# A change to a kernel

A Trainium2 kernel in raw Bass. Each change is traced through the code before it is run; then its result is given, and at the end why.

## The inputs

From the reference program:

~~~python
D_MODEL = 1024
BATCH = 1
SEQ = 256
DEPTH = 1
HEAD_DIM = 64
N_DIFF_HEADS = D_MODEL // 2 // (2 * HEAD_DIM)
DIFF_WIDTH = N_DIFF_HEADS * 2 * HEAD_DIM
N_DIL_HEADS = D_MODEL // 2 // HEAD_DIM
DIL_WIDTH = N_DIL_HEADS * HEAD_DIM
MIX_WIDTH = DIFF_WIDTH + DIL_WIDTH
DIL_PATTERNS = ((128, 1), (512, 4), (2048, 16))
N_BUCKETS = 32
REL_MAX_DIST = 1024
Q_BLOCK = 128
N_EXPERTS = 16
EC_K = 2
D_FF = 256 * ((8 * D_MODEL // 3 + 255) // 256)
NORM_EPS = 1e-6
SUBLN_EPS = 1e-5
NEG = -1e30
DEPTH_2 = 2
GRID_W = 64
CTX_LEN = 256
N_MIXERS = 3
ROPE_THETA = 10000.0
LN_EPS = 1e-5
RMS_EPS = 1e-6
D_FF_2 = 4 * D_MODEL
MLA_HEADS = 8
MLA_Q_RANK = 512
MLA_KV_RANK = 256
MLA_NOPE = 128
MLA_ROPE = 64
MLA_V = 128
NA_HEADS = 16
NA_HEAD_DIM = D_MODEL // NA_HEADS
NA_WIN_ROWS = 8
NA_WIN_COLS = 16
GQA_HEAD_DIM = 128
GQA_Q_HEADS = D_MODEL // GQA_HEAD_DIM
GQA_KV_HEADS = GQA_Q_HEADS // 4
GQA_GROUP = GQA_Q_HEADS // GQA_KV_HEADS
_drawn_inputs = setup_inputs
def setup_inputs(seed=0):
    out = dict(first_inputs(seed))
    for name, value in second_inputs(seed + 1).items():
        if name != "x":
            out[name + "_2"] = value
    return out
def setup_inputs(seed=0):
    import zlib
    import numpy as np
    out = dict(_drawn_inputs(seed))
    spreads = {}
    factors = {'lam_q1': 3.134,
     'lam_q2': 8.0,
     'subln_g': 4.225,
     'norm2_g': 3.586,
     'norm_f_g': 2.85,
     'mla_q_norm_2': 8.0,
     'mla_kv_norm_2': 8.0,
     'na_b_qkv_2': 8.0,
     'na_rpb_2': 8.0}
    for name, (base, spread) in spreads.items():
        noise = np.random.default_rng([zlib.crc32(name.encode()), seed]).standard_normal(out[name].shape)
        drawn = base * np.exp(spread * noise) if base else spread * noise
        out[name] = __import__('jax').numpy.asarray(drawn.astype(out[name].dtype))
    for name, factor in factors.items():
        out[name] = (out[name] * factor).astype(out[name].dtype)
    return out
~~~

## The kernel

This version passes the check below. Parts that the changes do not touch are left out, as marked.

~~~python
from contextlib import ExitStack
import numpy as np
import concourse.bass as bass
from concourse import mybir
F32 = mybir.dt.float32
ALU = mybir.AluOpType
ACT = mybir.ActivationFunctionType
AX = mybir.AxisListType
P = 128
D = 1024
KC = D // P
S = 256
NT = S // P
HD = 64
# ... lines 15 to 29 left out
SLOTS, SLOT = 8, 3072
REL = 2 * S - 1
WIN = 3 * P
ADA_W = N_IN // 8
# ... lines 34 to 40 stand in the diff
    cst[:, C_FLIP:C_FLIP + P] = np.eye(P)[::-1]
    c = np.arange(GRID_W)
# ... lines 43 to 62 left out
class Steps:
    def __init__(self, sem, names):
        self.sem, self.names, self.done = sem, list(names), 0
    def __call__(self, name):
        assert self.names[self.done] == name, (self.names[self.done], name)
        self.done += 1
        return 1
    def at(self, name):
        return self.names.index(name) + 1
class Count:
    def __init__(self, sem):
        self.sem, self.n = sem, 0
    def take(self, k):
        self.n += k
        return self.n - k
class Job:
    def __init__(self, mms, evac, on, last_of=()):
        self.mms, self.evac, self.on, self.last_of = mms, evac, on, last_of
def build(nc, A):
    ctx = ExitStack()
    with nc.Block(no_gpsimd_drain=True) as block, ctx:
        def sem(name):
            return ctx.enter_context(nc.semaphore(name))
        def sb(name, shape, on=None):
            return (on or ctx).enter_context(nc.sbuf_tensor(name, [P] + list(shape), F32))
# ... lines 88 to 94 stand in the diff
        zeros = sb("zeros", [P])
        cx = sb("cx", [NT, D])
# ... lines 97 to 101 left out
        ident = cst[:, C_ID:C_ID + P]
        flip = cst[:, C_FLIP:C_FLIP + P]
        slot_loaded = [sem(f"slot{i}_loaded") for i in range(SLOTS)]
        job_done = Count(sem("job_done"))
        job_act = Count(sem("job_act_evac"))
        job_dve = Count(sem("job_dve_evac"))
# ... lines 108 to 113 left out
        out_done = Count(sem("out_done"))
        ada_done = Count(sem("ada_done"))
        mlp_used = Count(sem("mlp_piece_used"))
        relu_done = Count(sem("relu_done"))
        square_done = Count(sem("square_done"))
        pieces = []
        released = {}
# ... lines 121 to 129 left out
        class Loop:
            def __init__(self, srcs, turns):
                assert len(srcs) % SLOTS == 0
                self.srcs, self.turns, self.n0, self.used = srcs, turns, len(pieces), {}
                for i in range(len(srcs) * turns):
                    if i < SLOTS:
                        plan(*srcs[i](0))
                    else:
                        loads[len(pieces) % SLOTS] += 1
                        arrival[len(pieces)] = 16 * loads[len(pieces) % SLOTS]
                        pieces.append(None)
            def arrived(self, pe, m, i):
                pe.wait_ge(slot_loaded[(self.n0 + i) % SLOTS], m * (16 * len(self.srcs) // SLOTS) + arrival[self.n0 + i])
                return self.n0 + i
# ... lines 144 to 169 left out
        def slot(n, cols):
            return ring[:, n % SLOTS, 0:cols]
        def feed(sp, limit=None):
            while fed[0] < len(pieces) and (limit is None or fed[0] < limit):
# ... lines 174 to 176 left out
                if n >= SLOTS:
                    sp.wait_ge(*released[n - SLOTS])
# ... lines 179 to 182 left out
                sp.dma_start(dst, src).then_inc(slot_loaded[n % SLOTS], 16)
                fed[0] += 1
        def arrived(pe, n):
            pe.wait_ge(slot_loaded[n % SLOTS], arrival[n])
        class Run:
            def __init__(self, jobs, banks=(0, 1, 2, 3)):
                self.jobs, self.banks = jobs, banks
                self.base = job_done.take(len(jobs))
                self.pos, self.count = [], {"act": 0, "dve": 0}
                self.first = {"act": job_act.take(sum(j.on == "act" for j in jobs)),
                              "dve": job_dve.take(sum(j.on == "dve" for j in jobs))}
                for j in jobs:
                    self.count[j.on] += 1
                    self.pos.append(self.count[j.on])
            def out_of(self, eng, i):
                j = self.jobs[i]
                s = job_act if j.on == "act" else job_dve
                eng.wait_ge(s.sem, self.first[j.on] + self.pos[i])
            def finished(self, eng):
                for on, s in (("act", job_act), ("dve", job_dve)):
                    if self.count[on]:
                        eng.wait_ge(s.sem, self.first[on] + self.count[on])
            def pe(self, pe):
                seen = set()
                for i, j in enumerate(self.jobs):
# ... lines 208 to 210 left out
                    for (rows, lo, hi), lhsT, rhs, start, stop, tr, piece in j.mms:
# ... lines 212 to 216 left out
                        else:
                            last = nc.tensor.matmul(bank[0:rows, lo:hi], lhsT, rhs, start=start, stop=stop)
# ... lines 219 to 226 stand in the diff
                        j.evac(ps[:, self.banks[i % len(self.banks)], :]).then_inc(s.sem, 1)
        class Pass(Run):
            def __init__(self, jobs, banks, per, used=None):
                super().__init__(jobs, banks)
                self.per, self.used = per, used
            def part(self, i):
                w = 512 // self.per
                return ps[:, self.banks[i // self.per], w * (i % self.per):w * (i % self.per) + w]
            def pe(self, pe, free=None):
                depth = len(self.jobs[0].mms)
                for k in range(depth):
                    for i, j in enumerate(self.jobs):
# ... lines 239 to 245 left out
                        if k == depth - 1:
                            last.then_inc(job_done.sem, 1)
                    if self.used is not None:
                        if k < depth - 1:
                            last.then_inc(self.used, 1)
                            released[piece] = (self.used, k + 1)
                        else:
                            released[piece] = (job_done.sem, self.base + len(self.jobs))
            def ev(self, eng, on):
                for i, j in enumerate(self.jobs):
# ... lines 256 to 261 stand in the diff
        def to_dve(out, scale=None, bias=None, cols=None):
            def go(bank):
# ... lines 264 to 272 left out
        def turn(i, out, scale=None, bias=None, cols=None):
            if i % 2 == 0:
                return to_act(out, 1.0 if scale is None else scale, 0.0 if bias is None else bias, cols), "act"
            return to_dve(out, scale, bias, cols), "dve"
        def transposes(n, src, dst, scale=None, bias=None):
# ... lines 278 to 285 left out
        class Attention:
            def __init__(self, name, units, probs, probsT, fill=None, bank=0):
                self.units, self.probs, self.probsT, self.fill = units, probs, probsT, fill
                self.bank = bank
                n = len(units)
                self.b = {k: c.take(n) for k, c in (("s", score_done), ("m", max_done), ("e", exp_done),
                                                    ("t", probT_done), ("ts", probT_sb), ("pv", pv_done),
                                                    ("o", out_done))}
                self.scaled = 0
            def finished(self, eng):
                eng.wait_ge(out_done.sem, self.b["o"] + len(self.units))
            def pe(self, pe):
                for _ in self.pe_units(pe):
                    pass
# ... lines 300 to 404 left out
            def __init__(self, name, units, pairs, probs, probsT, evac):
                self.units, self.pairs, self.probs, self.probsT, self.evac = units, pairs, probs, probsT, evac
                self.per = len(units) // len(pairs)
                self.scored, self.top, self.exped, self.inverse, self.scaled, self.turned, self.copied, self.valued, self.out = \
                    (sem(f"{name}_{n}") for n in ("scored", "top", "exp", "inverse", "scaled", "turned", "copied",
                                                  "valued", "out"))
            def finished(self, eng):
                eng.wait_ge(self.out, len(self.pairs))
# ... lines 413 to 495 left out
        dve_own = sem("dve_own")
        dve_count = [0]
        def link(dve, ins):
            dve_count[0] += 1
            ins.then_inc(dve_own, 1)
            dve.wait_ge(dve_own, dve_count[0])
        def view(tile, a, b):
            return tile[:, :, :].rearrange("p k s -> p (k s)")[:, 0:a * b].rearrange("p (a b) -> p a b", a=a)
        def rms_names(n):
            return [f"sq{i}" for i in range(n)] + ["sd"]
        def rms_act(act, acts, dves, srcs, junk, at):
            for i, src in enumerate(srcs):
                nc.scalar.activation(junk[:, 0:src.shape[1]], src, ACT.Square,
                                     accum_out=small[:, at + i:at + i + 1]).then_inc(acts.sem, acts(f"sq{i}"))
                act.wait_ge(acts.sem, acts.at(f"sq{i}"))
            act.wait_ge(dves.sem, dves.at("var"))
            nc.scalar.activation(small[:, at:at + len(srcs)], small[:, at:at + len(srcs)], ACT.Sqrt)\
              .then_inc(acts.sem, acts("sd"))
        def rms_dve(dve, acts, dves, groups, at):
            n = sum(g[0] for g in groups)
            dve.wait_ge(acts.sem, acts.at(f"sq{n - 1}"))
# ... lines 517 to 521 left out
            last.then_inc(dves.sem, dves("var"))
            dve.wait_ge(acts.sem, acts.at("sd"))
            link(dve, nc.vector.reciprocal(small[:, at:at + n], small[:, at:at + n]))
        def ln_dve(dve, acts, dves, y, gain, shift, stats, which=""):
# ... lines 526 to 529 left out
            var = stats[:, :, 13:14]
            nc.vector.tensor_scalar(small[:, 40:42], var.rearrange("p t o -> p (t o)"), 1e-5, None, ALU.add)\
              .then_inc(dves.sem, dves("ln_var" + which))
            dve.wait_ge(acts.sem, acts.at("ln_sd" + which))
            link(dve, nc.vector.reciprocal(small[:, 42:44], small[:, 42:44]))
            for t in range(NT):
                link(dve, nc.vector.tensor_scalar(y[:, t, :], y[:, t, :], stats[:, t, 12:13], small[:, 42 + t:43 + t],
                                                  ALU.subtract, ALU.mult))
                link(dve, nc.vector.tensor_tensor(y[:, t, :], y[:, t, :], gain, ALU.mult))
                last = nc.vector.tensor_tensor(y[:, t, :], y[:, t, :], shift, ALU.add)
# ... lines 540 to 545 stand in the diff
        ada_w = A["ada_w_2"]
        ada_ids = [[], []]
# ... lines 548 to 551 left out
        def ada_piece(pe, layer, i, base, bank0):
# ... lines 553 to 560 left out
            released[n] = (ada_done.sem, base + i + 1)
        def ada_jobs(layer, half, rows):
            jobs = []
            for b in range(2):
                chunk = 24 * half + 12 * b
                mms = [((P, P * c, P * c + P), rows[:, b, P * c:P * c + P], ident, True, True, True, None) for c in range(3)]
                def ev(bank, chunk=chunk):
                    src = bank[:, 0:ADA_W].rearrange("p (c j s) -> p j c s", c=3, j=4)[:, :, :, 0:2]
                    dst = modc[:, layer, chunk:chunk + 12, :].rearrange("p (j c) s -> p j c s", c=3)
                    add = vcol[:, V_ADA + 48 * layer + chunk:V_ADA + 48 * layer + chunk + 12]\
                        .rearrange("p (j c o) -> p j c o", c=3, o=1).to_broadcast([P, 4, 3, 2])
                    return nc.vector.tensor_tensor(dst, src, add, ALU.add)
                jobs.append(Job(mms, ev, "dve"))
            return jobs
        def mod(layer, which, c, stream):
            return modc[:, layer, which * KC + c, stream:stream + 1]
# ... lines 577 to 580 left out
        def plan_square(w, rows=3):
            where = {}
            for lo in range(0, KC, rows):
                hi = min(lo + rows, KC)
# ... lines 585 to 592 left out
        rows_loaded = sem("rows_loaded")
# ... lines 594 to 601 left out
        first = ExitStack()
        h = sb("h", [NT, D], first)
        hT = sb("hT", [KC, S], first)
        early = ExitStack()
# ... lines 606 to 609 left out
        probsT = sb("probsT", [2, 512], early)
        vrow = sb("vrow", [2, P], early)
# ... lines 612 to 618 stand in the diff
        t1 = sem("p1_table_stored")
        win_loaded = sem("window_loaded")
# ... lines 621 to 627 left out
        run_h = Run(transposes(KC, lambda t, c: h[:, t, c * P:(c + 1) * P], lambda c: hT[:, c, :],
                               scale=lambda c: vc(V_N1 + c)))
        run_b = Run(tjobs, (4,))
        def projections():
            jobs = []
            cols = [0, 512, 1536, 2048]
            for n in range(16):
                lo = cols[n // 4] + (n % 4) * P
# ... lines 636 to 649 left out
        run_p = Pass(projections(), (0, 1, 2, 3, 4, 5, 6, 7), 2)
        run_pv = Pass(value_jobs(), (0, 1, 2, 3), 1, w_in_used)
# ... lines 652 to 658 stand in the diff
            run_h.pe(pe)
            pe.wait_ge(table_loaded, 16 * 3)
# ... lines 661 to 669 left out
        def _(sp):
# ... lines 671 to 673 left out
            sp.dma_start(cx[:, :, :], A["ctx_2"].rearrange("b (t p) d -> p (b t) d", p=P)).then_inc(cx_loaded, 16)
# ... lines 675 to 681 left out
        def _(act):
            def load(dst, src, landed=rows_loaded):
                act.dma_start(dst, src).then_inc(landed, 16)
# ... lines 685 to 691 stand in the diff
                load(vrow[at % P:at % P + n, at // P, :], a)
            load(hot[0:32, :], A["bucket_hot"], table_loaded)
# ... lines 694 to 703 left out
            act.wait_ge(v1.sem, v1.at("var"))
            nc.scalar.activation(small[:, 0:NT], small[:, 0:NT], ACT.Sqrt).then_inc(a1.sem, a1("sd"))
            for i, name in enumerate(("lam_q1", "lam_k1", "lam_q2", "lam_k2")):
                load(lamv[:, i, :], A[name].partition_broadcast(P), lam_loaded)
            act.dma_start(w_r[:, :, :], A["w_router"].rearrange("l (k p) e -> p (l k) e", p=P)).then_inc(wr_loaded, 16)
# ... lines 709 to 807 left out
        GROUPS = D_FF2 // (2 * P)
# ... lines 809 to 843 left out
        TURN = 4
        ORDER = [(1, 0), (1, 1), (2, 0), (1, 2), (2, 1), (1, 3), (2, 2), (2, 3)]
# ... lines 846 to 851 left out
        id_nao = plan_square(A["na_w_o_2"].rearrange("l (k p) f -> p (l k) f", p=P), 2)
        mlp_n = plan_mlp(1)
# ... lines 854 to 932 left out
            pe.wait_ge(v2.sem, v2.at("slot"))
# ... lines 934 to 1007 left out
            nc.vector.tensor_scalar(work[0:16, :], affT[0:16, :], -1.0, None, ALU.add).then_inc(v2.sem, v2("slot"))
# ... lines 1009 to 1022 left out
        ln_loaded = Count(sem("ln_loaded"))
        streams = (x, cx)
        def modulated(layer, which, s, dst, off=0):
            y = streams[s]
            return transposes(KC, lambda t, c: y[:, t, c * P:(c + 1) * P], lambda c: dst[:, c, off:off + S],
                              scale=lambda c: mod(layer, which + 1, c, s), bias=lambda c: mod(layer, which, c, s))
# ... lines 1029 to 1036 left out
        def load_ln(act, which, layer, lnb):
            for i, g in enumerate("gb"):
                act.dma_start(lnb[:, i, :], A[f"ln{which}_{g}_2"][layer:layer + 1, :].partition_broadcast(P)
                              .rearrange("q o d -> q (o d)")).then_inc(ln_loaded.sem, 16)
            ln_loaded.take(32)
        def gated(bank, part, gate):
            link(nc.vector, nc.vector.tensor_tensor(bank, bank, gate, ALU.mult))
            return nc.vector.scalar_tensor_tensor(part, part, ALPHA, bank, ALU.mult, ALU.add)
        def square_jobs(oT, where, s, gB):
            jobs = []
            for t in range(NT):
                for half in range(2):
                    mms = [((P, 0, 512), oT[:, k, t * P:(t + 1) * P], sq_at(where, k, 512 * half, 512 * half + 512),
                            k == 0, k == KC - 1, False, where[k][0]) for k in range(KC)]
                    part = streams[s][:, t, 512 * half:512 * half + 512]
# ... lines 1052 to 1055 left out
        class LatentAttention:
            def __init__(self, s, ids, buf, banks):
                self.s, self.buf = s, buf
                name = f"mla{s}"
# ... lines 1060 to 1066 stand in the diff
                            slot(ids["dq"][k // 4], 4 * Q_RANK)[:, (k % 4) * Q_RANK:(k % 4 + 1) * Q_RANK],
                            k == 0, k == KC - 1, False, ids["dq"][k // 4]) for k in range(KC)]
# ... lines 1069 to 1077 left out
                self.run_c = Run(transposes(4, lambda t, c: cq[:, t, c * P:(c + 1) * P], lambda c: cqT[:, c, :],
                                            scale=lambda c: vc(V_QN + c))
                                 + transposes(2, lambda t, c: ckv[:, t, c * P:(c + 1) * P], lambda c: ckvT[:, c, :],
                                              scale=lambda c: vc(V_KVN + c))
# ... lines 1082 to 1116 left out
                self.v = Steps(sem(f"{name}_dve"), ["var", "norms"] + ["rope_q"] * (s == 0))
# ... lines 1118 to 1138 left out
            def rope(self, dve, y, groups, table, t):
                v5 = y.rearrange("p (g a b f) -> p g a b f", g=groups, a=2, b=2)
                x1, x2 = (v5[:, :, :, b, :] for b in range(2))
# ... lines 1142 to 1164 left out
            def dve_down(self, dve):
                cq, ckv, kpe, v = self.buf["cq"], self.buf["ckv"], self.buf["kpe"], self.v
# ... lines 1167 to 1172 stand in the diff
                    nc.vector.tensor_scalar(ckv[:, t, 0:KV_RANK], ckv[:, t, 0:KV_RANK], small[:, 2 + t:3 + t],
                                            None, ALU.mult)
# ... lines 1175 to 1214 left out
        stats = sb("stats_c", [NT, 14], ex)
        buf = {"hT": hT, "qT": view(h, KC, S), "qpe": sb("c_qpe", [NT, 512], ex), "qpeT": sb("c_qpeT", [4, S], ex)}
# ... lines 1217 to 1224 left out
        lnb = view(pair_buf, 2, D)
        gB = view(buf["qpe"], 1, D)[:, 0, :]
        m_relu, m_h1 = view(buf["qT"], 4, 512)[:, 0:2, :], view(buf["qT"], 4, 512)[:, 2:4, :]
        CB = (4, 5, 6, 7)
        lat = LatentAttention(1, ids_c, buf, CB)
# ... lines 1230 to 1352 left out
                    pe.wait_ge(cv.sem, cv.at("ln_done"))
# ... lines 1354 to 1439 left out
            act.wait_ge(cv.sem, cv.at("ln_done"))
# ... lines 1441 to 1455 left out
        def _(dve):
# ... lines 1457 to 1468 left out
            dve.wait_ge(ln_loaded.sem, 32)
# ... lines 1470 to 1488 left out
            dve.wait_ge(ln_loaded.sem, 64)
# ... lines 1490 to 1496 left out
        second = ExitStack()
        gB = sb("gB", [D], second)
# ... lines 1499 to 1505 stand in the diff
            act.dma_start(lnb[:, 0, :], A["norm_f_g"].partition_broadcast(P)).then_inc(ln_loaded.sem, 16)
            ln_loaded.take(16)
            rms_act(act, af, vf, [x[:, t, :] for t in range(NT)], gB, 0)
        @block.sync
        def _(sp):
# ... lines 1511 to 1529 stand in the diff
                pe.wait_ge(a.sem, a.at("pre"))
# ... lines 1531 to 1540 left out
            def _(sp):
                feed(sp)
# ... lines 1543 to 1554 stand in the diff
            def _(dve):
                att.finished(dve)
                run_pre.ev(dve, "dve")
                run_pre.finished(dve)
                if dve_post:
# ... lines 1560 to 1586 stand in the diff
            @block.tensor
            def _(pe):
                banks_free(pe)
                run_gate.pe(pe)
                run_gate.finished(pe)
                for b in range(4):
# ... lines 1593 to 1624 stand in the diff
            def _(sp):
                feed(sp)
                loop.feed(sp)
                feed(sp)
# ... lines 1629 to 1646 stand in the diff
            def _(dve):
# ... lines 1648 to 1669 stand in the diff
               {"hT": [KC, S], "qT": [MLA_HEADS, S], "cq": [NT, Q_RANK], "ckv": [NT, KV_RANK + ROPE], "kpe": [NT, 2 * ROPE],
                "cqT": [4, S], "ckvT": [2, S], "qpe": [NT, 512], "qpeT": [4, S], "kT": [KC, S], "kpeT": [S],
                "va": [NT, D]}.items()}
        lat = LatentAttention(0, ids_x, buf, (0, 1, 2, 3))
# ... lines 1674 to 1681 stand in the diff
            lat.pe_norm(pe)
            lat.pe_q(pe)
# ... lines 1684 to 1708 left out
        def one_plus(dve, i):
            part = modc[:, 1, 8 * i:8 * i + 8, :]
            link(dve, nc.vector.tensor_scalar(part, part, 1.0, None, ALU.add))
        class SecondHalf:
            def __init__(self):
                self.rows = ada_rows
                self.rows_out = sem("ada_rows_out")
# ... lines 1716 to 1723 left out
        banks_free, normed = mixer_end("mla0_end", 0, 0, lat.att, lat.o, buf["qT"], ids_x["o"],
                                       (ada_jobs(1, 0, rows1), act_pre, lambda dve: one_plus(dve, 1)), second_half)
# ... lines 1726 to 1739 left out
            def __init__(self):
                self.cleared, self.ready = sem("na_zeros"), sem("na_tables")
# ... lines 1742 to 1751 left out
            def pe(self, pe):
                pe.wait_ge(window_loaded, 32)
                self.runs[0].pe(pe)
                self.runs[0].finished(pe)
                self.runs[1].pe(pe)
# ... lines 1757 to 1769 left out
        normed = mlp("mlp_x", 0, 0, mlp_x, banks_free, normed, load_window, second_half, tables)
# ... lines 1771 to 1773 left out
        st = ExitStack()
        kT = sb("na_kT", [KC, 2 * S], st)
        va_x = sb("na_v", [NT, D], st)
        va = lambda t: (vac if t < NT else va_x)[:, t % NT, :]
        hT2 = sb("na_hT", [KC, 2 * S], st)
# ... lines 1779 to 1785 stand in the diff
            return piece[:, (k % 2) * D + lo:(k % 2) * D + lo + n]
        for n in range(KC):
            mms = [((P, 0, S), na_w(0, k, n * P, P), hT2[:, k, S:2 * S], k == 0, k == KC - 1, False,
                    id_na[0][k // 2]) for k in range(KC)]
            def ev(bank, n=n):
                return nc.vector.tensor_scalar(qT[:, n, :], bank[:, 0:S], vc(V_BQKV + n), HD ** -0.5, ALU.add, ALU.mult)
# ... lines 1792 to 1797 left out
        for t in range(2 * NT):
            for half in range(2):
                mms = [((P, 0, 512), hT2[:, k, t * P:(t + 1) * P], na_w(2, k, 512 * half, 512), k == 0, k == KC - 1, False,
                        id_na[2][k // 2]) for k in range(KC)]
                def ev(bank, t=t, half=half):
                    return nc.vector.tensor_tensor(va(t)[:, 512 * half:512 * half + 512], bank,
                                                   vb[:, 512 * half:512 * half + 512], ALU.add)
                jobs.append(Job(mms, ev, "dve", id_na[2] if (t, half) == (3, 1) else ()))
        run_n = Run(jobs + ada_jobs(1, 1, ada_rows), (4, 5, 6, 7, 0, 1, 2, 3))
# ... lines 1807 to 1829 stand in the diff
            one_plus(dve, 4)
        flat = hT2[:, :, :].rearrange("p k s -> p (k s)")
        probsT = [flat[:, 2048 * i:2048 * i + 2048].rearrange("p (b c q) -> p b c q", b=2, c=4) for i in range(2)]
        probs = naw[:, :, :].rearrange("p h f -> p (h f)")[:, 0:3072].rearrange("p (u b k) -> p u b k", u=3, b=2)
        oT = qT
# ... lines 1835 to 1847 left out
        att = PairAttention("na", units, pairs_na, probs, probsT, lambda j, bank: nc.vector.tensor_copy(oT[:, j, :], bank))
# ... lines 1849 to 1858 left out
        @block.vector
        def _(dve):
# ... lines 1861 to 1876 stand in the diff
        "ln1_g_2", "ln1_b_2", "ln2_g_2", "ln2_b_2", "mlp_w1_2", "mlp_w2_2", "mla_w_dq_2", "mla_q_norm_2",
        "mla_w_uq_2", "mla_w_dkv_2", "mla_kv_norm_2", "mla_w_ukv_2", "mla_w_o_2", "na_w_qkv_2", "na_b_qkv_2",
# ... lines 1879 to 1894 left out
~~~

## The check

Each version is built for the chip and then run in the instruction-level simulator with its race detector on. The run must end, and the outputs must be finite and agree with the reference within bounds. A version can fail by a data race, a semaphore race, a deadlock, NaN or inf, wrong values, a read of memory that it has not written, or a refusal by the build. The simulator fills memory that was never written with NaN and refuses most reads of bytes that still belong to an earlier tile.

## Change 1, to the kernel above

~~~diff
--- before.py
+++ after.py
@@ -34,7 +34,7 @@
 NA_WIN = 5 * RPB_W + GRID_W
 TABLE = 6 * GRID_W
 C_ID, C_FLIP, C_MASK, C_ROPE, C_IOTA, C_ALL = 0, 128, 256, 512, 768, 800
-V_ADA, V_N1, V_N2, V_C, V_SUB, V_QN, V_KVN, V_BQKV, V_ALL = 0, 96, 104, 112, 128, 129, 133, 135, 159
+V_ADA, V_N1, V_N2, V_C, V_SUB, V_QN, V_KVN, V_BQKV, V_LN, V_NF, V_ALL = 0, 96, 104, 112, 128, 129, 133, 135, 159, 223, 231
 def shape_constants():
     cst = np.zeros((P, C_ALL), np.float32)
     cst[:, C_ID:C_ID + P] = np.eye(P)
@@ -88,7 +88,7 @@
         ps = ctx.enter_context(nc.psum_tensor("ps", [P, 8, 512], F32))
         ring = sb("ring", [SLOTS, SLOT])
         cst = sb("cst", [C_ALL])
-        vcol = sb("vcol", [160])
+        vcol = sb("vcol", [232])
         x = sb("x", [NT, D])
         modc = sb("modc", [2, 48, 2])
         small = sb("small", [64])
@@ -219,8 +219,8 @@
                     last.then_inc(job_done.sem, 1)
                     for piece in j.last_of:
                         released[piece] = (job_done.sem, self.base + i + 1)
-            def ev(self, eng, on):
-                for i, j in enumerate(self.jobs):
+            def ev(self, eng, on, lo=0, hi=None):
+                for i, j in list(enumerate(self.jobs))[lo:hi]:
                     if j.on == on:
                         eng.wait_ge(job_done.sem, self.base + i + 1)
                         s = job_act if on == "act" else job_dve
@@ -256,6 +256,21 @@
                     if j.on == on:
                         eng.wait_ge(job_done.sem, self.base + (i // self.per + 1) * self.per)
                         j.evac(self.part(i)).then_inc((job_act if on == "act" else job_dve).sem, 1)
+        class Turned(Pass):
+            def __init__(self, y, dst, scale, bias, banks=(0, 1, 2, 3)):
+                jobs = []
+                for c in range(KC):
+                    ev, on = turn(c // 2, dst(c), scale(c), bias(c))
+                    jobs.append(Job([], ev, on))
+                super().__init__(jobs, banks, 2)
+                self.y = y
+            def pe(self, pe, normed):
+                for t in range(NT):
+                    normed(pe, t)
+                    for c in range(KC):
+                        last = nc.tensor.transpose(self.part(c)[:, t * P:t * P + P], self.y[:, t, c * P:(c + 1) * P], ident)
+                        if t == NT - 1:
+                            last.then_inc(job_done.sem, 1)
         def to_act(out, scale=1.0, bias=0.0, cols=None):
             return lambda bank: nc.scalar.activation(out, bank if cols is None else bank[:, 0:cols],
                                                      ACT.Identity, bias=bias, scale=scale)
@@ -540,6 +555,33 @@
                 if t + 1 < NT:
                     link(dve, last)
             last.then_inc(dves.sem, dves("ln_done" + which))
+        def ln_names():
+            return [f"ln_{n}{t}" for t in range(NT) for n in ("var", "done")]
+        def ln_stats(dve, y, stats, t, h):
+            return nc.vector.bn_stats(stats[:, t, 6 * h:6 * h + 6], y[:, t, 512 * h:512 * h + 512])
+        def ln_norm(dve, acts, dves, y, stats, t):
+            link(dve, nc.vector.bn_aggr(stats[:, t, 12:14], stats[:, t, 0:12]))
+            nc.vector.tensor_scalar(small[:, 40 + t:41 + t], stats[:, t, 13:14], 1e-5, None, ALU.add)\
+              .then_inc(dves.sem, dves(f"ln_var{t}"))
+            dve.wait_ge(acts.sem, acts.at(f"ln_sd{t}"))
+            link(dve, nc.vector.reciprocal(small[:, 42 + t:43 + t], small[:, 42 + t:43 + t]))
+            nc.vector.tensor_scalar(y[:, t, :], y[:, t, :], stats[:, t, 12:13], small[:, 42 + t:43 + t],
+                                    ALU.subtract, ALU.mult).then_inc(dves.sem, dves(f"ln_done{t}"))
+        def ln_root(act, acts, dves, t):
+            act.wait_ge(dves.sem, dves.at(f"ln_var{t}"))
+            nc.scalar.activation(small[:, 42 + t:43 + t], small[:, 40 + t:41 + t], ACT.Sqrt)\
+              .then_inc(acts.sem, acts(f"ln_sd{t}"))
+        def ln_gain(dve, y, t):
+            link(dve, nc.vector.tensor_tensor(y[:, t, :], y[:, t, :], lnb[:, 0, :], ALU.mult))
+            return nc.vector.tensor_tensor(y[:, t, :], y[:, t, :], lnb[:, 1, :], ALU.add)
+        def fold_ln(dve, fold, kind, ln_layer, layer, which):
+            gain = vcol[:, V_LN + 32 * kind + 8 * ln_layer:V_LN + 32 * kind + 8 * ln_layer + 8]
+            shift = vcol[:, V_LN + 32 * kind + 16 + 8 * ln_layer:V_LN + 32 * kind + 16 + 8 * ln_layer + 8]
+            one_plus_sc = modc[:, layer, 8 * (which + 1):8 * (which + 1) + 8, 0:1].rearrange("p c o -> p (c o)")
+            sh = modc[:, layer, 8 * which:8 * which + 8, 0:1].rearrange("p c o -> p (c o)")
+            nc.vector.tensor_tensor(fold[:, 0, :], gain, one_plus_sc, ALU.mult)
+            link(dve, nc.vector.tensor_tensor(fold[:, 1, :], shift, one_plus_sc, ALU.mult))
+            link(dve, nc.vector.tensor_tensor(fold[:, 1, :], fold[:, 1, :], sh, ALU.add))
         def ln_act(act, acts, dves, which=""):
             act.wait_ge(dves.sem, dves.at("ln_var" + which))
             nc.scalar.activation(small[:, 42:44], small[:, 40:42], ACT.Sqrt).then_inc(acts.sem, acts("ln_sd" + which))
@@ -612,7 +654,7 @@
         hot = sb("hot", [512], early)
         rel_b = sb("rel_b", [12], early)
         plog = sb("plog", [512], early)
-        lamv = sb("lamv", [4, HD], early)
+        lamv = probsT[:, 0, 0:4 * HD].rearrange("p (a d) -> p a d", a=4)
         junk = view(probs, 1, D)[:, 0, :]
         a1 = Steps(sem("p1_act"), rms_names(NT) + ["silu", "lam"])
         v1 = Steps(sem("p1_dve"), ["zeros", "cols", "var", "h0", "h1", "lamsum", "scp"])
@@ -652,7 +694,7 @@
         x_dram = A["x"].rearrange("b (t p) d -> p (b t) d", p=P)
         @block.tensor
         def _(pe):
-            pe.wait_ge(rows_loaded, 16 * 10)
+            pe.wait_ge(rows_loaded, 16 * 15)
             run_v.pe(pe)
             run_v.finished(pe)
             pe.wait_ge(v1.sem, v1.at("h1"))
@@ -685,7 +727,8 @@
             load(cst[:, :], A["cst"])
             rows = [("ada_b_2", V_ADA, 96), ("norm1_g", V_N1, 8), ("norm2_g", V_N2, 8), ("c_2", V_C, 8),
                     ("c_ctx_2", V_C + 8, 8), ("subln_g", V_SUB, 1), ("mla_q_norm_2", V_QN, 4),
-                    ("mla_kv_norm_2", V_KVN, 2), ("na_b_qkv_2", V_BQKV, 24)]
+                    ("mla_kv_norm_2", V_KVN, 2), ("na_b_qkv_2", V_BQKV, 24), ("ln1_g_2", V_LN, 16),
+                    ("ln1_b_2", V_LN + 16, 16), ("ln2_g_2", V_LN + 32, 16), ("ln2_b_2", V_LN + 48, 16), ("norm_f_g", V_NF, 8)]
             for name, at, n in rows:
                 a = A[name]
                 a = a.rearrange("(n f) -> n f", f=P) if len(a.shape) == 1 else a.rearrange("l (n f) -> (l n) f", f=P)
@@ -1060,7 +1103,8 @@
                 hT, qT, cq, ckv, kpe, cqT, ckvT, qpe, qpeT = (buf[k] for k in
                                                               ("hT", "qT", "cq", "ckv", "kpe", "cqT", "ckvT", "qpe", "qpeT"))
                 kT, kpeT, va = (kTc, kpeTc, vac) if s else (buf["kT"], buf["kpeT"], buf["va"])
-                self.run_t = Run(modulated(0, 0, s, hT), banks)
+                self.run_t = Run(modulated(0, 0, s, hT), banks) if s else \
+                    Turned(x, lambda c: hT[:, c, :], lambda c: fold[:, 0, c:c + 1], lambda c: mod(0, 0, c, 0), banks)
                 jobs = []
                 for t in range(NT):
                     mms = [((P, 0, Q_RANK), hT[:, k, t * P:(t + 1) * P],
@@ -1167,6 +1211,10 @@
                 self.run_t.ev(dve, "dve")
                 self.run_d.ev(dve, "dve")
                 self.run_d.finished(dve)
+                if self.s == 0:
+                    dve.wait_ge(ln_loaded.sem, ln_loaded.n)
+                    for t in range(NT):
+                        nc.vector.tensor_tensor(x[:, t, :], x[:, t, :], lnb[:, 0, :], ALU.mult)
                 rms_dve(dve, self.a, v, [(NT, Q_RANK, 1e-6), (NT, KV_RANK, 1e-6)], 0)
                 for t in range(NT):
                     nc.vector.tensor_scalar(cq[:, t, :], cq[:, t, :], small[:, t:t + 1], None, ALU.mult)
@@ -1499,7 +1547,8 @@
         lnb = sb("lnb", [2, D], second)
         stats = sb("stats", [NT, 14], second)
         ada_rows = sb("ada_rows", [2, ADA_W], second)
-        af, vf = Steps(sem("pf_act"), rms_names(NT)), Steps(sem("pf_dve"), ["var", "x"])
+        fold = sb("fold", [2, KC], second)
+        af, vf = Steps(sem("pf_act"), rms_names(NT)), Steps(sem("pf_dve"), ["var", "x0", "x1"])
         @block.scalar
         def _(act):
             act.wait_ge(e_add, N_EXPERTS + 1)
@@ -1511,19 +1560,19 @@
             feed(sp)
         @block.vector
         def _(dve):
+            link(dve, nc.vector.tensor_tensor(fold[:, 0, :], vcol[:, V_NF:V_NF + 8],
+                                              modc[:, 0, 8:16, 0:1].rearrange("p c o -> p (c o)"), ALU.mult))
             rms_dve(dve, af, vf, [(NT, D, 1e-6)], 0)
-            dve.wait_ge(ln_loaded.sem, ln_loaded.n)
             for t in range(NT):
-                last = nc.vector.scalar_tensor_tensor(x[:, t, :], x[:, t, :], small[:, t:t + 1], lnb[:, 0, :],
-                                                      ALU.mult, ALU.mult)
-            last.then_inc(vf.sem, vf("x"))
-        def mixer_end(name, layer, s, att, o, oT, where, before=None, beside=None):
+                nc.vector.tensor_scalar(x[:, t, :], x[:, t, :], small[:, t:t + 1], None, ALU.mult)\
+                  .then_inc(vf.sem, vf(f"x{t}"))
+        def mixer_end(name, layer, s, att, o, oT, where, before=None, beside=None, lnb_free=None):
             pre, act_pre, dve_post = before or ([], None, None)
             run_pre = Run(pre)
             run_gate = Run(gate_jobs(layer, 2, s, gB), (4, 5))
             run_t = Run(transposes(KC, lambda t, c: o[:, t, c * P:(c + 1) * P], lambda c: oT[:, c, :]) if o is not None else [])
             run_w = Run(square_jobs(oT, where, s, gB), (4, 5, 6, 7))
-            a, v = Steps(sem(f"{name}_act"), ["pre", "ln_sd"]), Steps(sem(f"{name}_dve"), ["ln_var", "ln_done"])
+            a, v = Steps(sem(f"{name}_act"), ["pre", "ln_sd0", "ln_sd1"]), Steps(sem(f"{name}_dve"), ln_names())
             @block.tensor
             def _(pe):
                 att.finished(pe)
@@ -1543,12 +1592,15 @@
             @block.scalar
             def _(act):
                 att.finished(act)
+                if lnb_free:
+                    lnb_free(act)
                 load_ln(act, 1, layer, lnb)
                 last = act_pre(act) if act_pre else nc.scalar.activation(small[:, 60:61], zeros[:, 0:1], ACT.Identity)
                 last.then_inc(a.sem, a("pre"))
                 run_gate.ev(act, "act")
                 run_t.ev(act, "act")
-                ln_act(act, a, v)
+                for t in range(NT):
+                    ln_root(act, a, v, t)
                 if beside:
                     beside.act(act)
             @block.vector
@@ -1560,27 +1612,32 @@
                     dve_post(dve)
                 run_gate.ev(dve, "dve")
                 run_t.ev(dve, "dve")
+                fold_ln(dve, fold, 0, layer, layer, 3)
                 run_gate.finished(dve)
-                run_w.ev(dve, "dve")
-                run_w.finished(dve)
-                dve.wait_ge(ln_loaded.sem, ln_loaded.n)
-                ln_dve(dve, a, v, streams[s], lnb[:, 0, :], lnb[:, 1, :], stats)
+                for t in range(NT):
+                    for half in range(2):
+                        i = 2 * t + half
+                        run_w.ev(dve, "dve", i, i + 1)
+                        run_w.out_of(dve, i)
+                        last = ln_stats(dve, x, stats, t, half)
+                    link(dve, last)
+                    ln_norm(dve, a, v, x, stats, t)
             def banks_free(eng):
                 run_w.finished(eng)
-            def normed(eng):
-                eng.wait_ge(v.sem, v.at("ln_done"))
+            def normed(eng, t):
+                eng.wait_ge(v.sem, v.at(f"ln_done{t}"))
             return banks_free, normed
-        def mlp(name, layer, s, loop, banks_free, input_normed, prefetch=None, beside=None, tail=None):
+        def mlp(name, layer, s, loop, banks_free, input_normed, prefetch=None, beside=None, tail=None, finish=None):
             st = ExitStack()
             hT = sb(f"{name}_hT", [KC, S], st)
             relu = sb(f"{name}_relu", [2, 2 * S], st)
-            h1 = sb(f"{name}_h1", [2, 2, S], st)
+            h1 = sb(f"{name}_h1", [TURN, 2, S], st)
             run_gate = Run(gate_jobs(layer, 5, s, gB), (4, 5))
-            run_t = Run(modulated(layer, 3, s, hT))
+            run_t = Turned(x, lambda c: hT[:, c, :], lambda c: fold[:, 0, c:c + 1], lambda c: fold[:, 1, c:c + 1])
             if tail:
                 tail.plan()
-            a, v = Steps(sem(f"{name}_act"), ["ln_sd"]), Steps(sem(f"{name}_dve"), ["ln_var", "ln_done"])
-            used = mlp_used.take(8 * GROUPS // TURN)
+            a, v = Steps(sem(f"{name}_act"), ["ln_sd0", "ln_sd1"]), Steps(sem(f"{name}_dve"), ["gain"] + ln_names())
+            used = mlp_used.take(8 * GROUPS // TURN + 2)
             rb, qb = relu_done.take(GROUPS), square_done.take(GROUPS)
             turns = GROUPS // TURN
             pos = {wg: i + 1 for i, wg in enumerate(ORDER)}
@@ -1593,32 +1650,54 @@
                     nc.tensor.matmul(ps[:, 4 + b, :], zeros[:, :], cst[:, 0:512], start=True, stop=True)
                 if beside:
                     pe.wait_ge(beside.rows_out, 1)
-                input_normed(pe)
-                run_t.pe(pe)
+                run_t.pe(pe, input_normed)
                 run_t.finished(pe)
-                with pe.Fori(0, turns) as m:
+                def first(m, g, i):
+                    n = loop.arrived(pe, m, i)
+                    w1 = slot(n, KC * 2 * P).rearrange("p (k f) -> p k f", k=KC)
+                    for fc in range(2):
+                        for k in range(KC):
+                            last = nc.tensor.matmul(ps[:, g % 2, S * fc:S * fc + S], w1[:, k, fc * P:(fc + 1) * P],
+                                                    hT[:, k, :], start=(k == 0), stop=(k == KC - 1))
+                    return last
+                def second(m, g, i, t, half):
+                    w2 = slot(loop.n0 + i, 2 * D).rearrange("p (k f) -> p k f", k=2)
+                    for fc in range(2):
+                        last = nc.tensor.matmul(ps[:, 4 + 2 * t + half, :], h1[:, g, fc, t * P:(t + 1) * P],
+                                                w2[:, fc, 512 * half:512 * half + 512], start=False, stop=True,
+                                                skip_group_check=True)
+                    return last
+                with pe.Fori(0, turns - 1) as m:
                     for i, (w, g) in enumerate(ORDER):
-                        n = loop.arrived(pe, m, i)
                         if w == 1:
-                            w1 = slot(n, KC * 2 * P).rearrange("p (k f) -> p k f", k=KC)
-                            for fc in range(2):
-                                for k in range(KC):
-                                    last = nc.tensor.matmul(ps[:, g % 2, S * fc:S * fc + S],
-                                                            w1[:, k, fc * P:(fc + 1) * P], hT[:, k, :],
-                                                            start=(k == 0), stop=(k == KC - 1))
+                            last = first(m, g, i)
                         else:
+                            loop.arrived(pe, m, i)
                             pe.wait_ge(square_done.sem, m * TURN + (qb + g + 1))
-                            w2 = slot(n, 2 * D).rearrange("p (k f) -> p k f", k=2)
                             for t in range(NT):
                                 for half in range(2):
-                                    for fc in range(2):
-                                        last = nc.tensor.matmul(ps[:, 4 + 2 * t + half, :],
-                                                                h1[:, g % 2, fc, t * P:(t + 1) * P],
-                                                                w2[:, fc, 512 * half:512 * half + 512],
-                                                                start=False, stop=True, skip_group_check=True)
+                                    last = second(m, g, i, t, half)
                         last.then_inc(mlp_used.sem, 1)
                         loop.uses(i, mlp_used.sem, used + i + 1, 8)
                 loop.end()
+                m = turns - 1
+                at = {}
+                for i, (w, g) in enumerate(ORDER):
+                    if w == 1:
+                        last = first(m, g, i)
+                    else:
+                        at[g] = i
+                        loop.arrived(pe, m, i)
+                        pe.wait_ge(square_done.sem, m * TURN + (qb + g + 1))
+                        for half in range(2):
+                            last = second(m, g, i, 0, half)
+                    last.then_inc(mlp_used.sem, 1)
+                for half in range(2):
+                    for g in range(TURN):
+                        last = second(m, g, at[g], 1, half)
+                    last.then_inc(mlp_used.sem, 1)
+                for g in range(TURN):
+                    released[loop.n0 + SLOTS * m + at[g]] = (mlp_used.sem, used + 8 * turns + 2)
                 if tail:
                     tail.pe(pe)
             @block.sync
@@ -1629,18 +1708,19 @@
             @block.scalar
             def _(act):
                 run_gate.ev(act, "act")
-                input_normed(act)
-                load_ln(act, 2, layer, lnb)
                 if prefetch:
                     prefetch(act)
                 run_t.ev(act, "act")
+                act.wait_ge(v.sem, v.at("gain"))
+                load_ln(act, 2, layer, lnb)
                 with act.Fori(0, turns) as m:
                     for g in range(TURN):
                         act.wait_ge(mlp_used.sem, m * 8 + (used + pos[1, g]))
                         nc.scalar.activation(relu[:, g % 2, :], ps[:, g % 2, :], ACT.Relu).then_inc(relu_done.sem, 1)
+                ln_root(act, a, v, 0)
                 if tail:
                     tail.runs[0].ev(act, "act")
-                ln_act(act, a, v)
+                ln_root(act, a, v, 1)
                 if tail:
                     tail.runs[1].ev(act, "act")
             @block.vector
@@ -1648,22 +1728,32 @@
                 run_gate.ev(dve, "dve")
                 run_t.ev(dve, "dve")
                 run_gate.finished(dve)
+                for t in range(NT):
+                    last = ln_gain(dve, x, t)
+                last.then_inc(v.sem, v("gain"))
+                if tail:
+                    fold_ln(dve, fold, 1, layer, layer + 1, 0)
                 with dve.Fori(0, turns) as m:
                     for g in range(TURN):
                         dve.wait_ge(relu_done.sem, m * TURN + (rb + g + 1))
-                        nc.vector.tensor_tensor(h1[:, g % 2, :, :].rearrange("p a b -> p (a b)"), relu[:, g % 2, :],
+                        nc.vector.tensor_tensor(h1[:, g, :, :].rearrange("p a b -> p (a b)"), relu[:, g % 2, :],
                                                 relu[:, g % 2, :], ALU.mult).then_inc(square_done.sem, 1)
-                dve.wait_ge(mlp_used.sem, used + 8 * turns)
+                dve.wait_ge(v.sem, v.at("gain"))
                 for t in range(NT):
                     for half in range(2):
-                        last = gated(ps[:, 4 + 2 * t + half, :], streams[s][:, t, 512 * half:512 * half + 512],
-                                     gB[:, 512 * half:512 * half + 512])
-                link(dve, last)
-                dve.wait_ge(ln_loaded.sem, ln_loaded.n)
-                ln_dve(dve, a, v, streams[s], lnb[:, 0, :], lnb[:, 1, :], stats)
+                        dve.wait_ge(mlp_used.sem, used + 8 * turns + (1 + half) * t)
+                        link(dve, gated(ps[:, 4 + 2 * t + half, :], x[:, t, 512 * half:512 * half + 512],
+                                        gB[:, 512 * half:512 * half + 512]))
+                        last = ln_stats(dve, x, stats, t, half)
+                    link(dve, last)
+                    ln_norm(dve, a, v, x, stats, t)
+                    if finish:
+                        dve.wait_ge(ln_loaded.sem, ln_loaded.n)
+                        dve.wait_ge(v.sem, v.at(f"ln_done{t}"))
+                        finish(dve, t)
             st.close()
-            def normed(eng):
-                eng.wait_ge(v.sem, v.at("ln_done"))
+            def normed(eng, t):
+                eng.wait_ge(v.sem, v.at(f"ln_done{t}"))
             return normed
         st = ExitStack()
         buf = {k: sb(f"x_{k}", shape, st) for k, shape in
@@ -1674,8 +1764,7 @@
         ada1_base = ada_done.take(2 * KC)
         @block.tensor
         def _(pe):
-            pe.wait_ge(vf.sem, vf.at("x"))
-            lat.run_t.pe(pe)
+            lat.run_t.pe(pe, lambda pe, t: pe.wait_ge(vf.sem, vf.at(f"x{t}")))
             lat.pe_down(pe)
             for i in range(5):
                 ada_piece(pe, 1, i, ada1_base, 4)
@@ -1779,7 +1868,10 @@
         qT = kTc
         vb = gB
         na_loaded = sem("na_loaded")
-        run_tc = Run(modulated(1, 0, 1, hT2, 0) + modulated(1, 0, 0, hT2, S))
+        run_tc = Run(modulated(1, 0, 1, hT2, 0))
+        run_tx = Turned(x, lambda c: hT2[:, c, S:2 * S], lambda c: fold[:, 0, c:c + 1], lambda c: fold[:, 1, c:c + 1])
+        na_gain = sem("na_gain")
+        na_lnb = ln_loaded.n
         jobs = []
         def na_w(which, k, lo, n):
             piece = slot(id_na[which][k // 2], 2 * D)
@@ -1807,23 +1899,31 @@
         @block.tensor
         def _(pe):
             tables.runs[1].finished(pe)
-            normed(pe)
             run_tc.pe(pe)
             run_tc.finished(pe)
+            run_tx.pe(pe, normed)
+            run_tx.finished(pe)
             run_n.pe(pe)
         @block.sync
         def _(sp):
             feed(sp)
         @block.scalar
         def _(act):
-            normed(act)
+            normed(act, 1)
             act.dma_start(vb[:, :], A["na_b_qkv_2"][0:1, 2 * D:3 * D].partition_broadcast(P)
                           .rearrange("q o d -> q (o d)")).then_inc(na_loaded, 16)
             run_tc.ev(act, "act")
+            run_tx.ev(act, "act")
             run_n.ev(act, "act")
         @block.vector
         def _(dve):
             run_tc.ev(dve, "dve")
+            run_tx.ev(dve, "dve")
+            run_tx.finished(dve)
+            dve.wait_ge(ln_loaded.sem, na_lnb)
+            for t in range(NT):
+                last = ln_gain(dve, x, t)
+            last.then_inc(na_gain, 1)
             dve.wait_ge(na_loaded, 16)
             run_n.ev(dve, "dve")
             run_n.finished(dve)
@@ -1861,16 +1961,22 @@
             dve.wait_ge(tables.cleared, 1)
             dve.wait_ge(tables.ready, 1)
             att.dve(dve)
-        banks_free, normed = mixer_end("na_end", 1, 0, att, None, oT, id_nao)
+        banks_free, normed = mixer_end("na_end", 1, 0, att, None, oT, id_nao, lnb_free=lambda act: act.wait_ge(na_gain, 1))
         st.close()
         window_st.close()
         stored = sem("stored")
-        normed = mlp("mlp_n", 1, 0, mlp_n, banks_free, normed)
+        out_ready = sem("out_ready")
+        def finish(dve, t):
+            link(dve, nc.vector.tensor_tensor(x[:, t, :], x[:, t, :], lnb[:, 0, :], ALU.mult))
+            nc.vector.tensor_tensor(x[:, t, :], x[:, t, :], lnb[:, 1, :], ALU.add).then_inc(out_ready, 1)
+        normed = mlp("mlp_n", 1, 0, mlp_n, banks_free, normed, finish=finish)
         @block.sync
         def _(sp):
-            normed(sp)
-            sp.dma_start(A["out"].rearrange("b (t p) d -> p (b t) d", p=P), x[:, :, :]).then_inc(stored, 16)
-            sp.wait_ge(stored, 16)
+            out_dram = A["out"].rearrange("b (t p) d -> p (b t) d", p=P)
+            for t in range(NT):
+                sp.wait_ge(out_ready, t + 1)
+                sp.dma_start(out_dram[:, t, :], x[:, t, :]).then_inc(stored, 16)
+            sp.wait_ge(stored, 32)
         second.close()
 _INS = ["x", "norm1_g", "w_in", "lam_q1", "lam_k1", "lam_q2", "lam_k2", "subln_g", "w_out", "rel_bias", "norm2_g",
         "w_router", "w_gate", "w_up", "w_down", "norm_f_g", "c_2", "ctx_2", "c_ctx_2", "ada_w_2", "ada_b_2",
~~~

### Trace

1. Hunks in diff order.
   - Constants: V_LN = 159, V_NF = 223, V_ALL = 231. `vcol` grows from 160 to 232 columns.
   - `Run.ev` takes `lo`/`hi`. The new `Turned` pass puts two transposed columns in each of four banks.
   - New helpers: `ln_names`, `ln_stats`, `ln_norm`, `ln_root`, `ln_gain`, `fold_ln`.
   - `lamv` becomes a view of `probsT`. Row loads: the wait goes from 16*10 to 16*15.
   - Latent attention of stream 0 uses `Turned` with `fold`. `dve_down` multiplies x by `lnb[:, 0, :]`.
   - Final norm: new `fold` tile, and steps `x0`, `x1`.
   - `mixer_end`: LN per t, gain and shift deferred, `ln_loaded` wait removed.
   - `mlp`: `h1` has TURN slots, the last trip is peeled, `ln_gain` comes early, `fold_ln` runs under `tail`, and `finish` is added.
   - NA block: `run_tx`, `na_gain`, `na_lnb`. Output: one DMA per t.

2. Row loads. `cst` plus 9 rows gave 10 DMAs; 14 rows plus `cst` give 15, so 16*15 is right. Entry 159 lands at partition 159 % 128 = 31, row 1, and covers 31..46. The next ones start at 47, 63 and 79; `norm_f_g` covers 95..102. All fit in `vrow` [2, P], and 231 columns fit in 232. The transposes that fill `vcol` are left out.

3. `lamv` aliases the first 256 columns of `probsT[:, 0]`. The loads sit before the attention that uses `probsT`, but the reader of `lamv` is left out, so nothing is decided here.

4. `Turned`. For c = 0, 1, 4, 5, `turn(c // 2, ...)` gives "act"; for 2, 3, 6, 7 it gives "dve". With per = 2, c = 0, 1 share bank 0, c = 2, 3 bank 1, c = 6, 7 bank 3, so one engine evacuates each bank. Does an evacuation start while PE still writes its bank? `Pass.ev` waits for base + (i // 2 + 1) * 2, and only the t == 1 transposes increment. For c = 0 that is base + 2, after both columns of bank 0 have both halves. Closed.

5. Final norm. `fold[:, 0, :]` is written and linked before `x0` and `x1` are incremented. PE waits for those before transposing, and ACT waits for `job_done`, so the fold reads are ordered. The fold write now precedes the wait inside `rms_dve`; whether its bytes are free by then depends on left-out allocations. In `dve_down`, the last dve evacuation waits base + 8, so every transpose has read x before x is scaled; `dve.wait_ge(ln_loaded.sem, ln_loaded.n)` covers the norm_f gain in `lnb`. Closed.

6. `mixer_end`. ACT issues `load_ln(act, 1, layer, lnb)`: two DMAs into `lnb`, each `then_inc(ln_loaded.sem, 16)`. The removed DVE lines held `dve.wait_ge(ln_loaded.sem, ln_loaded.n)`. The new DVE lines use `ln_stats` and `ln_norm`, which touch x, `stats` and `small`, and `fold_ln`, which touches `vcol` and `modc`. None reads `lnb`, so within this block the removal is harmless. The obligation moves to the next reader.

7. Next reader: the `mlp` DVE block. It runs `run_gate.ev`, `run_t.ev`, `run_gate.finished(dve)`, then `last = ln_gain(dve, x, t)`. `ln_gain` reads `lnb[:, 0, :]` and `lnb[:, 1, :]`. Is there a wait for those two DMAs?
   - `run_gate` waits on `job_done`, `job_act` and `job_dve`, whose increments come from PE, ACT and DVE instructions.
   - `run_t.ev` waits on `job_done`, raised by transposes after `input_normed`, which waits on `ln_done0` and `ln_done1` from DVE itself.
   - ACT issued the DMAs and went on; its later increments follow the issue, not the landing. The Trainium skill's page on DMA says data has landed only once the full semaphore increment has arrived.
   - The only `ln_loaded` wait in the mlp DVE block is under `finish`, after this read.
   The previous DVE wait on this semaphore is in `dve_down`, and its value was taken before `load_ln` added 32. So in `mlp_x` the `lnb` read is unordered with the DMA writes. Elsewhere the change does wait: the NA block has `dve.wait_ge(ln_loaded.sem, na_lnb)` before its `ln_gain`. The suspicion stands. `mlp_n` repeats it after `na_end`.

8. `fold` in `mlp_x`. `tail` is `tables`, so after `ln_gain` DVE runs `fold_ln(dve, fold, 1, layer, layer + 1, 0)` and rewrites `fold`. Has ACT finished its evacuations of c = 0, 1, 4, 5, which read `fold[:, 0, c:c + 1]` and `fold[:, 1, c:c + 1]`? DVE waited on `job_done` for the transposes and on the gate jobs' evacuations, but never on `run_t.finished(dve)`. ACT may also be held up by `prefetch(act)` ahead of `run_t.ev`. This is a second unordered pair, a write after read.

9. Peeled last trip. `h1[:, g]` is rewritten in trip m + 1 only after `relu_done`, which follows PE's `first(m + 1, g)`. PE issues that after every `second(m, ...)`, and matmuls complete in program order. After 8 * turns increments two more follow. DVE waits used + 8 * turns for t = 0, then +1 and +2 for t = 1, matching `take(8 * GROUPS // TURN + 2)`. The four retained w2 pieces are released at +2. No cycle is seen.

10. `lnb` reload: ACT waits for "gain" before `load_ln(act, 2, ...)`, and for `na_gain` through `lnb_free`, so those overwrites are ordered after DVE's reads of `lnb`. The output DMAs wait for `out_ready` 1 and 2, then `stored` 32. Closed, apart from the missing wait of step 7.

11. Weighing. The `lnb` read of step 7 has no ordering with its DMA on any schedule, and it comes first in `mlp_x`. The `fold` overwrite of step 8 follows in the same block and has the same nature. A late DMA could also give wrong values, but a race detector should object to the unordered accesses first. Remaining doubt lies in left-out lines, such as an earlier phase failing differently. The forecast is a data race on `lnb` between `load_ln` and `ln_gain`.

Verdict before the run: it fails with a data race (chance of passing: 4 in 100).

### Result

The version failed with a data race.

~~~text
RaceCondition: Single-core race (core 0)
READ(lnb) without proper synchronization with prior op WRITE(lnb) that updates ln_loaded to 96, but this READ only waited on ln_loaded >= 80. The prior op is SDMA packets on HWDGE queue of Activation (qActDynamicHW) engines 0,1,2,3,4,5,6,7,8,9,10,11,12,13,14,15 (#28 on engine 0).
Prior Instruction I-6966 : ACT DMACopy wait:S[out_done]>=40 out=[dt.float32@lnb_set:[[2048, 128], [1, 1024]]] in=[dt.float32@in_ln1_g_2_set:[[0, 128], [1, 1024]]] queue=qActDynamicHW mode=Copy oob_is_err=True cce_op=AluOpType.bypass single_packet=False ant_dge_precooked=True  update:S[ln_loaded]+=16
Current Instruction I-7553 : DVE TensorTensor wait:S[job_dve_evac]>=114 out=[dt.float32@x_set:[[2048, 128], [1, 1024]]] in=[dt.float32@x_set:[[2048, 128], [1, 1024]], dt.float32@lnb_set:[[2048, 128], [1, 1024]]] op=AluOpType.mult  update:S[dve_own]++1
~~~

## Trying a fix

Step 7 found it: WRITE(lnb), raising ln_loaded to 96, is the gain load from `mixer_end`; READ(lnb) is `ln_gain` in `mlp_x`, covered only by the wait for 80 in `dve_down`. The read needs 112. Step 8's `fold` overwrite needs `run_t.finished(dve)` too.

~~~diff
--- before.py
+++ after.py
@@ -1633,4 +1633,5 @@
             relu = sb(f"{name}_relu", [2, 2 * S], st)
             h1 = sb(f"{name}_h1", [TURN, 2, S], st)
+            gain_loaded = ln_loaded.n
             run_gate = Run(gate_jobs(layer, 5, s, gB), (4, 5))
             run_t = Turned(x, lambda c: hT[:, c, :], lambda c: fold[:, 0, c:c + 1], lambda c: fold[:, 1, c:c + 1])
@@ -1729,4 +1730,6 @@
                 run_t.ev(dve, "dve")
                 run_gate.finished(dve)
+                run_t.finished(dve)
+                dve.wait_ge(ln_loaded.sem, gain_loaded)
                 for t in range(NT):
                     last = ln_gain(dve, x, t)
~~~

`gain_loaded` is taken before the mlp's own `load_ln` adds 32, so the wait asks for 112 in `mlp_x` and cannot deadlock against the reload that waits for "gain". ACT evacuates `run_t` before that wait as well, so `run_t.finished(dve)` can be met. `mlp_n` gets the same cure. The remaining risk is a fault hidden behind this one, in left-out allocations or the peeled trip. Chance of passing: 77 in 100.

The patched version passed the check.

The run confirms that the patched version passes in the simulator; it was not run on a chip. The wait cures the reported read. No run tested `run_t.finished(dve)` alone, so its need is argued from the code only. It gives up the overlap of `ln_gain` with ACT's evacuations. It could stand directly before `fold_ln` under `if tail:`, since `mlp_n` has no tail and does not rewrite `fold` there; that placement was not run.

## Why change 1 failed

The deciding rule is in the Trainium skill's DMA page: only the full completion increment shows that the data has landed. Before the change, `dve.wait_ge(ln_loaded.sem, ln_loaded.n)` stood directly before `ln_dve` in `mixer_end` and protected the read. A chip has no such order in the failing version either, so stale `lnb` is possible there, although much work separates the issue from the read (not run).

The trace in hindsight. The forecast before the run was right, and step 7 decided it. Its remark that `mlp_n` repeats the missing wait also holds by count: the loads before that read total 176, while the last DVE wait, `na_lnb`, is at 144. The same line in `mlp` covers it. Step 8's `fold` overwrite is a second fault by the printed code, which no run reported; in the patched version `run_t.finished(dve)` precedes `fold_ln`. Steps 2, 3 and 5 left parts to unseen lines. The result does not name them, and the patched version's pass settles them for the simulator only.

To carry over. When a change moves the first use of a DMA-loaded tile into a later block, check that the wait on its load semaphore moves along, by comparing the reader's last waited value with the total after the load. Check also that another engine's reads of a small shared tile such as `fold` are finished before it is rewritten.
